# A change to a kernel

A Trainium2 kernel in Tile. Each change is traced through the code before it is run; then its result is given, and at the end why.

## The inputs

From the reference program:

~~~python
D_MODEL = 2048
BATCH = 1
SEQ = 256
DEPTH = 2
MOBA_WIDTH = D_MODEL // 2
MOBA_HEAD_DIM = 64
MOBA_HEADS = MOBA_WIDTH // MOBA_HEAD_DIM
MOBA_BLOCK = 256
MOBA_TOPK = 3
MOBA_Q_CHUNK = 16
ROPE_THETA = 500000.0
ROPE_DIM = MOBA_HEAD_DIM // 4
GMLP_WIDTH = D_MODEL - MOBA_WIDTH
GMLP_CHUNK = 128
GMLP_GROUP_DIM = 128
GMLP_GROUPS = GMLP_WIDTH // GMLP_GROUP_DIM
GMLP_LN_EPS = 1e-5
EVEN_IN_WIDTH = 3 * MOBA_WIDTH + 2 * GMLP_WIDTH
RWKV_HEAD_DIM = 64
RWKV_HEADS = D_MODEL // RWKV_HEAD_DIM
DECAY_LORA = 96
AAA_LORA = 96
MV_LORA = 64
GATE_LORA = 256
RWKV_GN_EPS = 64e-5
D_FF = ((8 * D_MODEL // 3 + 255) // 256) * 256
CONV_WIDTH = 3
NORM_EPS = 1e-6
N_EVEN = (DEPTH + 1) // 2
N_ODD = DEPTH // 2
N_VRES = max(N_ODD - 1, 0)
kernel_name = 'hybrid_moba_gmlp_rwkv7_convffn'
_first_inputs = setup_inputs
_narrow_inputs = setup_inputs
~~~

The reference program's inputs, by name, type and shape:

~~~text
x: float32 [1, 256, 2048]
mix_norm_g: float32 [2, 2048]
ffn_norm_g: float32 [2, 2048]
final_norm_g: float32 [2048]
even_w_in: float32 [1, 2048, 5120]
even_w_out: float32 [1, 2048, 2048]
sgu_ln_g: float32 [1, 1024]
sgu_ln_b: float32 [1, 1024]
sgu_w: float32 [1, 8, 128, 128]
sgu_b: float32 [1, 8, 128]
rwkv_mu: float32 [1, 6, 2048]
rwkv_w_rkv: float32 [1, 3, 2048, 2048]
rwkv_w_o: float32 [1, 2048, 2048]
rwkv_w0: float32 [1, 2048]
rwkv_w1: float32 [1, 2048, 96]
rwkv_w2: float32 [1, 96, 2048]
rwkv_a0: float32 [1, 2048]
rwkv_a1: float32 [1, 2048, 96]
rwkv_a2: float32 [1, 96, 2048]
rwkv_g1: float32 [1, 2048, 256]
rwkv_g2: float32 [1, 256, 2048]
rwkv_k_k: float32 [1, 2048]
rwkv_k_a: float32 [1, 2048]
rwkv_r_k: float32 [1, 2048]
rwkv_gn_g: float32 [1, 2048]
rwkv_gn_b: float32 [1, 2048]
rwkv_v0: float32 [0, 2048]
rwkv_v1: float32 [0, 2048, 64]
rwkv_v2: float32 [0, 64, 2048]
ffn_w_up: float32 [2, 2048, 11264]
ffn_conv_w: float32 [2, 3, 5632]
ffn_conv_b: float32 [2, 5632]
ffn_w_down: float32 [2, 5632, 2048]
~~~

## The kernel

This version passes the check below. Parts that the changes do not touch are left out, as marked.

~~~python
import math
from contextlib import ExitStack
import numpy as np
import concourse.bass as bass
import concourse.tile as tile
from concourse import bass_utils, bacc, mybir
from concourse._compat import with_exitstack
F32 = mybir.dt.float32
F32R = mybir.dt.float32r
AF = mybir.ActivationFunctionType
ALU = mybir.AluOpType
AX = mybir.AxisListType
PSUM = bass.MemoryType.PSUM
P = 128
D = 2048
S = 256
KT = D // P
DFF = 5632
FT = DFF // P
NEG = -1.0e30
VEC = {}
def _vec_layout():
    off = 0
    for name, n in (("mix0", 16), ("ffn0", 16), ("mix1", 16), ("ffn1", 16), ("fin", 16),
                    ("mu", 96), ("w0", 16), ("a0", 16), ("kk", 16), ("ka", 16), ("rk", 16),
                    ("gnb", 16), ("cw0", 132), ("cb0", 44), ("cw1", 132), ("cb1", 44)):
        VEC[name] = off
        off += n
    return off
NVEC = _vec_layout()
CST = {"ident": 0, "cos": 128, "sin": 384, "amask": 640, "tril": 1024}
NCST = 1024 + 128
LEVELS = (2, 4, 8, 16)
CSR = {"aq": 0, "m1": 256, "eye": 288, "lev": 320, "par": 384, "sel": 386, "rst": 388}
NCSR = 388 + 4 * 65
DEC = math.exp(-0.5) / 2
KO = 12
BANKS = {"pd": 2, "pa": 1, "sc": 3}
class Trunk:
    def __init__(self, ctx, tc, a):
        self.ctx, self.tc, self.nc, self.a = ctx, tc, tc.nc, a
        nc = self.nc
        self.const = ctx.enter_context(tc.tile_pool(name="const", bufs=1))
        self.xpool = ctx.enter_context(tc.tile_pool(name="xpool", bufs=1))
        self.wpool = ctx.enter_context(tc.tile_pool(name="wpool", bufs=1))
        self.spool = ctx.enter_context(tc.tile_pool(name="spool", bufs=1))
        self.ps = ctx.enter_context(tc.tile_pool(name="ps", bufs=1, space=PSUM))
        self.turn = 0
        self.x2 = [self.xpool.tile([P, 2, S], F32, name=f"x{k}") for k in range(KT // 2)]
        self.x = [self.x2[k // 2][:, k % 2] for k in range(KT)]
        self.vec = self.const.tile([P, NVEC], F32, name="vec")
        nc.sync.dma_start(self.vec[:, 0:16], a["vec"][:, 0:16])
        self.ident = self.const.tile([P, 128], F32, name="ident")
        self.mean_col = self.const.tile([P, 1], F32, name="mean_col")
        nc.gpsimd.memset(self.mean_col, 1.0 / D)
        warm = self.spool.tile([P, 1], F32, name="warm")
        nc.scalar.activation(warm, self.mean_col, AF.Gelu)
        self.mhalf = self.const.tile([P, 16], F32, name="mhalf")
        nc.gpsimd.memset(self.mhalf, -0.5)
    def bank(self, tag):
        return self.ps.tile([P, 512], F32, name=tag, bufs=BANKS[tag])
    def twin(self):
        return self.ps.tile([P, 2, 512], F32, name="pp")
    def dense_bank(self):
        self.turn += 1
        if self.turn % 4 < 2:
            return self.bank("pd")
        if self.turn % 4 == 2:
            self.two = self.twin()
        return self.two[:, self.turn % 2]
    def v(self, name, i=0, n=1):
        o = VEC[name] + i
        return self.vec[:, o:o + n]
    def load_w(self, src, n, np_=P):
        nc = self.nc
        raw = self.wpool.tile([P, 1024], F32, name="w_raw", bufs=4)
        if isinstance(src, list):
            n *= len(src)
            for i, s in enumerate(src):
                nc.sync.dma_start(raw[:np_, i * s.shape[-1]:(i + 1) * s.shape[-1]], s)
        else:
            nc.sync.dma_start(raw[:np_, :n], src)
        hi = self.wpool.tile([P, 1024], F32R, name="w_hi", bufs=3)
        lo = self.wpool.tile([P, 1024], F32R, name="w_lo", bufs=3)
        halves = [(slice(None, np_), slice(j, min(j + 512, n))) for j in range(0, n, 512)]
        for h in halves:
            nc.scalar.copy(hi[h], raw[h])
        for h in halves:
            nc.vector.tensor_sub(lo[h], raw[h], hi[h])
        return hi, lo
    def feed(self, blocks, pieces):
        nc = self.nc
        for src in blocks:
            n = src.shape[-1]
            raw = self.wpool.tile([P, 1024], F32, name="w_raw", bufs=4)
            nc.sync.dma_start(raw[:, :n], src)
            hi = self.wpool.tile([P, 1024], F32R, name="w_hi", bufs=3)
            lo = self.wpool.tile([P, 1024], F32R, name="w_lo", bufs=3)
            self.fed.append((hi, lo))
            for j in range(0, n, 512):
                e = min(j + 512, n)
                nc.scalar.copy(hi[:, j:e], raw[:, j:e])
                yield
            for j in range(0, n, pieces):
                nc.vector.tensor_sub(lo[:, j:j + pieces], raw[:, j:j + pieces], hi[:, j:j + pieces])
                yield
    def dense_f(self, xc, o, sub=2, n=None):
        nc = self.nc
        n = n or len(xc)
        for k in range(n):
            if k % 8 == 0:
                kn = min(8, n - k)
                self.fneed += (kn + 3) // 4
            if k % sub == 0:
                self.fneed += 1
                while self.fdone < self.fneed + AHEAD and next(self.feeder, self) is not self:
                    self.fdone += 1
                if k % 8 == 0:
                    hi, lo = self.fed.pop(0)
            j = k % 8 * P
            h, l = hi[:, j:j + P], lo[:, j:j + P]
            if k < n - 1:
                nc.tensor.matmul(o, h, xc[k], start=k == 0, stop=False)
            nc.tensor.matmul(o[:, 0:S], l, xc[k][:, 0:S], start=False, stop=False)
            if k == n - 1:
                nc.tensor.matmul(o, h, xc[k], start=False, stop=True)
            if (k + 1) % sub == 0:
                yield
    def dense_ag(self, src, xc, ps, mw=P, sub=None, n=None):
        nc = self.nc
        n = n or len(xc)
        w = mw * len(ps)
        step = 1024 // w
        load = lambda k0: self.load_w(src[:, k0 * w:min(k0 + step, n) * w], (min(k0 + step, n) - k0) * w)
        nxt = load(0)
        for k0 in range(0, n, step):
            kn = min(step, n - k0)
            hi, lo = nxt
            for k in range(k0, k0 + kn):
                if k == k0 + kn - 1 and k0 + kn < n:
                    nxt = load(k0 + kn)
                for i, o in enumerate(ps):
                    j = (k - k0) * w + i * mw
                    h, l = hi[:, j:j + mw], lo[:, j:j + mw]
                    xh, xl = xc[k][:, 0:S], xc[k][:, S:2 * S]
# ... lines 146 to 153 left out
                    if k == n - 1:
                        nc.tensor.matmul(o, h, xc[k], start=False, stop=True)
                if sub and (k + 1) % sub == 0:
                    yield
    def dense_a(self, src, xc, mw=P, ms=1, two=True):
        ps = [self.dense_bank()[:mw, 0:S * (1 + two)] for _ in range(ms)]
        for _ in self.dense_ag(src, xc, ps, mw):
            pass
        return ps
    def fold(self, out, o):
        t = self.spool.tile([P, S], F32, name="half", bufs=2)[:o.shape[0]]
        self.nc.scalar.copy(t, o[:, S:2 * S])
        self.nc.vector.tensor_add(out, o[:, 0:S], t)
    def accumulate(self, m, o):
        for h in range(0, o.shape[-1], S):
            self.nc.vector.tensor_add(self.x[m], o[:, h:h + S], self.x[m])
    def dense_bg(self, src, xc, ps, pre=lambda k: None, one=0):
        nc = self.nc
        n = KT
        def load(k0):
            pre(k0)
            cut = 1 if k0 < one else 2
            return [self.load_w(src[:, k * 512:(k + cut) * 512], 512 * cut) for k in range(k0, k0 + 2, cut)]
        nxt = load(0)
        for k0 in range(0, n, 2):
            cut = 1 if k0 < one else 2
            ws = nxt
            for k in (k0, k0 + 1):
                if k == k0 and k0 + 2 < n:
                    nxt = load(k0 + 2)
                j = (k - k0) % cut * 512
# ... lines 185 to 192 left out
    def dense_b(self, src, xc, pre=lambda k: None, one=0):
        ps = [self.dense_bank() for _ in range(2)]
        for _ in self.dense_bg(src, xc, ps, pre, one):
            pass
        return ps
    def norm_begin(self, g, pool, tag):
        self.ng = g
        self.nacc = None
        self.nxc = []
        self.npool, self.ntag = pool, tag
    def norm_square(self, k):
        nc = self.nc
        sq = self.spool.tile([P, S], F32, name="sq", bufs=2)
        nc.scalar.activation(sq, self.x[k], AF.Square)
        if k == KT - 1:
            self.nlast = sq
        elif k == 0:
            self.nacc = self.spool.tile([P, S], F32, name="sqacc")
            nc.gpsimd.tensor_scalar_add(self.nacc, sq, KT * 1e-6)
        else:
            nc.gpsimd.tensor_add(self.nacc, self.nacc, sq)
    def norm_gain(self, k):
        nc = self.nc
        x, g = self.x[k], self.v(self.ng, k)
        if self.ng == "fin":
            if k % 2 == 0:
                self.nxc.append(self.npool.tile([P, 2, S], F32, name=self.ntag))
            nc.scalar.activation(self.nxc[-1][:, k % 2], x, AF.Identity, scale=g)
        elif self.npool is not None:
            t = self.npool.tile([P, 2 * S], F32R, name=self.ntag)
# ... lines 223 to 226 left out
    def norm_feed(self, k):
        self.norm_square(k)
        self.norm_gain(k)
    def rsqrt_cols(self, out, src, eps):
        t = self.spool.tile([P, 16], F32, name="rs_tmp", bufs=2)
        n = out.shape[-1]
        self.nc.gpsimd.tensor_scalar_add(t[:, :n], src, eps)
        self.nc.gpsimd.tensor_tensor(out, t[:, :n], self.mhalf[:, :n], op=ALU.pow)
    def norm_end(self):
        nc = self.nc
# ... lines 237 to 241 left out
        self.rcol = self.spool.tile([P, 2], F32, name="rcol", bufs=2)
        ms = self.spool.tile([P, 2], F32, name="ms", bufs=2)
        nc.vector.tensor_copy(ms, ps[:, 0:2])
        nc.gpsimd.tensor_tensor(self.rcol, ms, self.mhalf[:, 0:2], op=ALU.pow)
        self.rb = self.spool.tile([P, S], F32, name="rb", bufs=1)
        pb = self.bank("pa")
# ... lines 248 to 253 left out
    def split(self, t, src):
        nc = self.nc
        hi, lo = t[:, 0:S], t[:, S:2 * S]
        if len(src.shape) == 3:
            hi, lo = (z.rearrange("p (c t) -> p c t", c=2) for z in (hi, lo))
        nc.scalar.copy(hi, src)
        nc.vector.tensor_sub(lo, src, hi)
    def residual(self, w, xc, ms=1):
        for m in range(0, KT, ms):
            for i, o in enumerate(self.dense_a(w[m // ms], xc, ms=ms, two=len(xc) >= KT and m < KT - 1)):
                self.accumulate(m + i, o)
                self.norm_feed(m + i)
    def first(self, k):
        self.nc.sync.dma_start(self.x2[k // 2], self.a["xT"][k // 2])
        for i in (k, k + 1):
            self.norm_gain(i)
    def even(self, xcp, ypool, ytag):
        nc, a = self.nc, self.a
        yc = [ypool.tile([P, 2 * S], F32R, name=ytag) for _ in range(KT)]
        with self.tc.tile_pool(name="even", bufs=1) as ev:
            self.norm_begin("mix0", xcp, "xc")
            xc = self.nxc
            ps0 = self.dense_b(a["w_evb"][0], xc, self.first, 2)
            for k in range(KT):
                self.norm_square(k)
            nc.sync.dma_start(self.ident, a["cst"][:, 0:128])
            lnb = ev.tile([P, 3, 1024], F32, name="lnb")
            c2 = ev.tile([P, NCST - 128], F32, name="cst2")
            wsT = ev.tile([P, 8, P], F32, name="wsT")
            cc = lambda n, w: c2[:, CST[n] - 128:CST[n] - 128 + w]
            def gains(b):
                cs = slice(512 * b, 512 * b + 512)
                nc.sync.dma_start(lnb[:, 0:2, cs], a["sgu_vec"][:, 0:2, cs].to_broadcast([P, 2, 512]))
            gains(0)
            def consts(k):
                if k == 6:
                    gains(1)
                elif k == 8:
                    nc.sync.dma_start(lnb[:, 2], a["sgu_vec"][:, 2].to_broadcast([P, 1024]))
                elif k == 10:
                    nc.sync.dma_start(wsT, a["sgu_wT"])
                elif k == 12:
                    nc.sync.dma_start(c2, a["cst"][:, 128:NCST])
                elif k == 14:
                    nc.sync.dma_start(self.vec[:, 16:NVEC], a["vec"][:, 16:NVEC])
            self.norm_end()
            vn = ev.tile([P, 2, 1024], F32, name="vn")
            for b in range(2):
                ps = ps0 if b == 0 else self.dense_b(a["w_evb"][b], xc, consts)
                for t in range(2):
                    gv = ev.tile([P, 4, P], F32, name="gv", bufs=2)
                    nc.scalar.activation(gv.rearrange("p a b -> p (a b)"), ps[t], AF.Gelu,
                                         scale=self.rcol[:, t:t + 1])
                    st = ev.tile([P, 4, 6], F32, name="st", bufs=2)
                    mv = ev.tile([P, 4, 2], F32, name="mv", bufs=2)
                    rs = ev.tile([P, 4], F32, name="rs", bufs=2)
# ... lines 310 to 320 left out
            wm = ev.tile([P, 8, P], F32, name="wm")
            nc.vector.tensor_mul(wm, wsT, cc("tril", P).unsqueeze(1).to_broadcast([P, 8, P]))
            for g in range(8):
                o, = self.dense_a(a["w_eva"][g], xc)
                u = ev.tile([P, S], F32, name="u", bufs=2)
                self.fold(u, o)
                nc.gpsimd.tensor_mul(u, u, self.rb)
                nc.scalar.activation(u, u, AF.Gelu)
                pm = self.bank("pa")
# ... lines 330 to 332 left out
                mx = ev.tile([P, 2, P], F32, name="mx", bufs=2)
                nc.vector.tensor_add(mx, pm[:, 0:S].rearrange("p (c t) -> p c t", c=2),
                                     lnb[:, 2, g * P:(g + 1) * P].unsqueeze(1).to_broadcast([P, 2, P]))
                nc.vector.tensor_mul(u, u, mx.rearrange("p c t -> p (c t)"))
                self.split(yc[8 + g], u)
            vt = ev.tile([P, 2, 1024], F32, name="vt")
            for b in range(2):
# ... lines 340 to 343 left out
            w = dict(vt=vt, xc=xc, cc=cc, qs=[ev.tile([P, S], F32, name=f"qs{i}") for i in range(2)])
            for n in ("cos", "sin"):
                w[n] = ev.tile([P, S], F32, name=n)
                nc.gpsimd.tensor_mul(w[n], cc(n, S), self.rb)
            for p in range(10):
                heads = self.heads_in(p, ev, w) if p < 8 else iter(())
                lead(heads, RL)
                weave((self.heads_values(p - 2, ev, w, yc), 3) if p >= 2 else (iter(()), 1),
                      (self.heads_scores(p - 1, ev, w), 4) if 1 <= p < 9 else (iter(()), 1),
                      (heads, 18 - RL))
        return yc[8:] + yc[:8]
    def heads_in(self, p, ev, w):
        nc = self.nc
        q = ev.tile([P, 2, S], F32, name="qk", bufs=3)
        for i in range(2):
            o = self.dense_bank()
            for k, _ in enumerate(self.dense_ag(self.a["w_eva"][8 + 2 * p + i], w["xc"], [o], sub=2)):
                if i and k == 4:
                    nc.vector.tensor_add(q[:, 0], q[:, 0], w["qs"][0])
                yield
            raw = ev.tile([P, S], F32, name="qraw", bufs=2)
            self.fold(raw, o)
            u = ev.tile([P, S], F32, name="qu", bufs=2)
# ... lines 367 to 373 left out
    def heads_scores(self, p, ev, w):
# ... lines 375 to 386 left out
        for h in range(2):
            e = ev.tile([P, 384], F32, name="e", bufs=4)
# ... lines 389 to 392 left out
        for e in es:
            mx = ev.tile([P, 4], F32, name="smx", bufs=4)
# ... lines 395 to 403 left out
    def heads_values(self, p, ev, w, yc):
# ... lines 405 to 408 left out
        for n, (e, mx) in zip(("pa", "sc"), zip(*w.pop(p))):
            rc = ev.tile([P, 2], F32, name="src", bufs=2)
# ... lines 411 to 416 left out
            pT = ev.tile([P, 384], F32, name="pT", bufs=2)
# ... lines 418 to 425 left out
        yield
        self.split(yc[p], po[:, 0:S])
    def ffn(self, l):
        nc, a = self.nc, self.a
        xc, hc = self.nxc, []
        with self.tc.tile_pool(name=f"ffn{l}", bufs=1) as fp:
            for j in range(FT):
# ... lines 433 to 435 left out
                gt = fp.tile([P, 2 + S], F32, name="gt", bufs=2)
                nc.gpsimd.memset(gt[:, 0:2], 0.0)
                self.fold(gt[:, 2:2 + S], og)
                nc.gpsimd.tensor_mul(gt[:, 2:2 + S], gt[:, 2:2 + S], self.rb)
                cv = fp.tile([P, S], F32, name="cv", bufs=2)
                nc.vector.tensor_scalar(cv, gt[:, 0:S], self.v(f"cw{l}", j), self.v(f"cb{l}", j),
# ... lines 442 to 446 left out
                sg = fp.tile([P, S], F32, name="sg", bufs=2)
                nc.scalar.activation(sg, cv, AF.Silu)
                up = fp.tile([P, S], F32, name="up", bufs=2)
                self.fold(up, ou)
                nc.gpsimd.tensor_mul(up, up, self.rb)
                nc.gpsimd.tensor_mul(up, up, sg)
                t = fp.tile([P, 2 * S], F32R, name="hc", bufs=FT)
                self.split(t, up)
# ... lines 455 to 458 left out
    def final(self, out):
        nc = self.nc
        for k, t in enumerate(self.nxc):
            for h in ((0, 1), (1, 2)) if k == 0 else ((0, 2),):
                e, rb = (nc.gpsimd, self.rb) if k % 3 == 2 else (nc.vector, self.pb)
                v = t[:, h[0]:h[1]]
                e.tensor_mul(v, v, rb.unsqueeze(1).to_broadcast([P, h[1] - h[0], S]))
                nc.sync.dma_start(out[k, :, h[0]:h[1]], v)
    def rwkv(self, xcp):
        nc, a, tc = self.nc, self.a, self.tc
        with ExitStack() as es:
            rp = es.enter_context(tc.tile_pool(name="rw", bufs=1))
            mp = es.enter_context(tc.tile_pool(name="rwm", bufs=16))
            cr = rp.tile([P, NCSR], F32, name="csr")
            nc.scalar.dma_start(cr, a["csr"])
            self.cc = lambda n, w, o=0: cr[:, CSR[n] + o:CSR[n] + o + w]
            hv = rp.tile([P, 4, 16], F32, name="hv")
# ... lines 476 to 480 left out
            vt = rp.tile([P, 2, D], F32, name="vt")
            tl = [rp.tile([P, 2 * S], F32R, name=f"tl{i}") for i in range(2)]
            sg = [rp.tile([P, 2 * S], F32R, name=f"sg{i}") for i in range(2)]
            with tc.tile_pool(name="rwh", bufs=1) as hp:
                hd, xv = [], []
                om = hp.tile([P, 16], F32, name="om")
                nc.vector.tensor_scalar(om, self.v("mu", 48, 16), -1.0, 1.0, op0=ALU.mult, op1=ALU.add)
                def spread(t, m):
                    nc.scalar.copy(t[:, 0:S], m)
                    nc.vector.tensor_sub(t[:, S:2 * S], m, t[:, 0:S])
                for k in range(KT):
                    t = hp.tile([P, 2 * S + 1], F32, name=f"hd{k}")
                    nc.gpsimd.memset(t[:, 0:1], 0.0)
                    hd.append(t)
                def first():
                    for k in range(KT):
# ... lines 497 to 499 left out
                        m = hp.tile([P, S], F32, name="mix", bufs=3)
# ... lines 501 to 503 left out
                        t = xcp.tile([P, 2 * S], F32R, name="xc")
# ... lines 505 to 507 left out
                def mix(i, k, pool, tag, bufs):
                    d = hd[k]
                    if i == 1:
                        nc.vector.tensor_sub(d[:, S + 1:2 * S + 1], d[:, 0:S], d[:, 1:S + 1])
                    m = pool.tile([P, S], F32, name=tag, bufs=bufs)
                    nc.vector.scalar_tensor_tensor(m, d[:, S + 1:2 * S + 1], self.v("mu", 16 * i + k),
                                                   d[:, 1:S + 1], op0=ALU.mult, op1=ALU.add)
                    return m
                def mixes(i, out, pool, tag):
                    for k in range(KT):
                        t = pool.tile([P, 2 * S], F32R, name=tag)
                        spread(t, mix(i, k, hp, "mix", 3))
                        out.append(t)
                        yield
                def value(b):
                    ps = [self.dense_bank() for _ in range(2)]
                    yield from self.dense_bg(a["w_v1"][b], xv, ps)
                    for t in range(2):
                        nc.scalar.copy(vt[:, t, b * 512:(b + 1) * 512], ps[t])
                    yield
                def lora(i, src, mw, ms, post):
# ... lines 529 to 534 left out
                    for k in range(KT):
                        if k % step == 0:
                            n = min(step, KT - k) * w
                            raw = self.wpool.tile([P, 1024], F32, name="w_raw", bufs=4)
                            nc.sync.dma_start(raw[:, :n], src[:, k * w:k * w + n])
                        for j in ms_:
                            c = k % step * w + j * mw
                            nc.tensor.matmul(ps[j], raw[:, c:c + mw], xc[k], start=k == 0, stop=k == KT - 1)
                        if k % 4 == 3:
                            for q in range(k + LA - 3, min(k + LA + 1, KT)):
                                xc.append(mix(i, q, hp, "mv", LA))
                                yield
                    post(ps)
                    yield
                def post_w(ps):
                    m = hp.tile([P, S], F32, name="mix", bufs=3)
                    nc.scalar.activation(m[:96], ps[0], AF.Tanh)
                    self.split(tl[0][:96], m[:96])
                def post_a(ps):
                    self.split(tl[1][:96], ps[0])
                def post_g(ps):
                    for i, o in enumerate(ps):
                        m = hp.tile([P, S], F32, name="mix", bufs=3)
                        nc.scalar.activation(m, o, AF.Tanh, scale=0.5)
                        nc.vector.tensor_scalar(m, m, 0.5, 0.5, op0=ALU.mult, op1=ALU.add)
                        self.split(sg[i], m)
                xk, xr = [], []
                mk, mr = mixes(2, xk, mp, "mx"), mixes(0, xr, xcp, "xc")
                lw = lora(1, a["w_l1w"], 96, 1, post_w)
                la = lora(4, a["w_l1a"], 96, 1, post_a)
                lg = lora(5, a["w_l1g"], P, 2, post_g)
                f = first()
                lead(f, 4)
                v0 = value(0)
                for k in range(8):
                    lead(f, 2)
                    lead(v0, 1)
                    if k >= 4:
                        lead(lw, 1)
                weave((v0, 1), (value(1), 9), (lw, 17 - 4), (take(mk, 8), 8))
                weave((value(2), 9), (la, 17), (mk, 8))
                v3 = value(3)
                lead(v3, 1)
                weave((v3, 8), (lg, 17), (mr, MR))
            w = dict(xk=xk, xr=xr, vt=vt, tl=tl, sg=sg)
            with tc.tile_pool(name="rws", bufs=1) as sp:
                yc = []
                def part(n, end=KO):
                    for p in range(len(yc), min(len(yc) + n, end)):
                        t = mp.tile([P, 2 * S], F32R, name="mx")
                        self.split(t, vt[:, :, p * P:(p + 1) * P])
                        yc.append(t)
                def early(m0, m1):
                    for m in range(m0, m1):
                        o = self.bank("pd")
                        yield from self.dense_f(yc, o)
                        self.accumulate(m, o)
                blocks = [a[n][m][:, j:min(j + 1024, w_)] for n, m_, w_ in (("w_kr", 32, D), ("w_o1", KT, KO * P))
                          for m in range(m_) for j in range(0, w_, 1024)]
                self.fed, self.fneed, self.fdone = [], 0, 0
                self.feeder = self.feed(blocks, 2 * P)
                for j in range(9):
                    chain = self.quad(j - 1, sp, w) if j else iter(())
                    tail = self.quad_tail(j - 2, sp, w) if j > 1 else iter(())
                    if j == 8:
                        part(KO)
                        chain = chained(chain, self.quad_tail(7, sp, w))
                        drive(chain, tail, early(0, KT), KT * KO // 2)
                    else:
                        drive(chain, tail, self.quad_in(j, sp, w, part if j == 7 else None), 34)
            part(KT, KT)
            self.norm_begin("ffn1", xcp, "xc")
            self.residual(a["w_o1b"], yc[KO:], 2)
    def mm3(self, o, wh, wl, t, start, stop):
        xh, xl = t[:, 0:S], t[:, S:2 * S]
        k = wh.shape[0]
        self.nc.tensor.matmul(o, wh, xh[:k], start=start, stop=False)
        self.nc.tensor.matmul(o, wh, xl[:k], start=False, stop=False)
        self.nc.tensor.matmul(o, wl, xh[:k], start=False, stop=stop)
    def quad_in(self, j, sp, w, part):
        nc, a, cc, hv = self.nc, self.a, self.cc, self.hv
        tt, act = nc.vector.tensor_tensor, nc.scalar.activation
        c4 = lambda t: t.rearrange("p (c t) -> p c t", c=4)
        flat = lambda t: t.rearrange("p c t -> p (c t)")
        d = dict(E=sp.tile([P, 2, 4, 65], F32, name="E"), Ei=sp.tile([P, 2, 4, 65], F32, name="Ei"),
                 fs=sp.tile([P, 2, 3], F32, name="fs", bufs=2), kk=sp.tile([P, 2, S], F32, name="kkt"),
                 kp=sp.tile([P, 2, S], F32, name="kp"), ta=sp.tile([P, 2, S], F32, name="ta"),
                 n8=sp.tile([P, 2, 2, 4], F32, name="n8", bufs=2), n4=sp.tile([P, 2, 4], F32, name="n4", bufs=2),
                 ar=sp.tile([P, 2, 2, 4, 64], F32, name="ar", bufs=2))
        for z in range(2):
            p = 2 * j + z
            pk = self.bank("pd")
            dk = self.dense_f(w["xk"], pk)
            wh, wl = self.load_w(a["w_l2"][p, :, 0:2 * P], 2 * P)
            yield from take(dk, 3 if z == 0 else 1)
            pz = self.bank("pa")
            for i in range(2):
                self.mm3(pz[:, i * S:(i + 1) * S], wh[:96, i * P:(i + 1) * P], wl[:96, i * P:(i + 1) * P],
                         w["tl"][i], True, True)
            th = sp.tile([P, 4, 65], F32, name="th")
            nc.gpsimd.memset(th[:, :, 0:1], 0.0)
            act(th[:, :, 1:65], c4(pz[:, 0:S]), AF.Tanh, scale=0.5, bias=hv[:, 0, p:p + 1])
            ta = d["ta"][:, z]
            act(ta, pz[:, S:2 * S], AF.Tanh, scale=0.5, bias=hv[:, 1, p:p + 1])
            yield from take(dk, 1)
            nc.vector.tensor_scalar_add(th[:, :, 1:65], th[:, :, 1:65], 1.0)
            cs = sp.tile([P, 4, 65], F32, name="cs")
            nc.vector.tensor_tensor_scan(flat(cs), cc("rst", 260), flat(th), 0.0, op0=ALU.mult, op1=ALU.add)
            yield from take(dk, 1)
            tt(th, cs, cs[:, :, 32:33].to_broadcast([P, 4, 65]), op=ALU.subtract)
            E, Ei = d["E"][:, z], d["Ei"][:, z]
            act(flat(E), flat(th), AF.Exp, scale=-DEC)
            act(flat(Ei), flat(th), AF.Exp, scale=DEC)
            yield from take(dk, 1)
            tt(d["fs"][:, z], E[:, 0:3, 64], Ei[:, 1:4, 0], op=ALU.mult)
            kp = d["kp"][:, z]
            nc.vector.tensor_scalar(kp, ta, hv[:, 2, p:p + 1], hv[:, 3, p:p + 1], op0=ALU.mult, op1=ALU.add)
            nc.vector.tensor_scalar(ta, ta, 0.5, 0.5, op0=ALU.mult, op1=ALU.add)
            nc.gpsimd.tensor_mul(c4(ta), c4(ta), Ei[:, :, 1:65])
            yield from dk
            pr = self.bank("pd")
            dr = self.dense_f(w["xr"], pr)
            yield from take(dr, 1)
            kk = d["kk"][:, z]
            sq = sp.tile([P, S], F32, name="ksq")
            kr = sp.tile([P, S], F32, name="kr", bufs=2)
            self.fold(kr, pk)
            act(kk, kr, AF.Copy, scale=self.v("kk", p))
            act(sq, kr, AF.Square, scale=self.v("kk", p))
            nc.gpsimd.tensor_mul(kp, kr, kp)
            for _ in dr:
                if part and z:
                    part(2)
                yield
            ge = lambda t: t.rearrange("p (g e) t -> p g e t", e=2)
            rr = sp.tile([P, S], F32, name="kr", bufs=2)
            self.fold(rr, pr)
            tt(d["ar"][:, z, :, 0::3], ge(c4(rr)), ge(E)[:, :, :, 1:65], op=ALU.mult)
            nc.vector.scalar_tensor_tensor(rr, rr, self.v("rk", p), kp, op0=ALU.mult, op1=ALU.mult)
            if z == 0:
                w["sums"] = lambda: self.sums((sq, rr), d, 0)
            else:
                self.sums((sq, rr), d, 1)
            w[j] = d
            yield
            if z == 0:
                w["sums"]()
    def sums(self, ts, d, z):
        nc = self.nc
        pb = self.bank("sc")
        for i, t in enumerate(ts):
            for c in range(2):
                nc.tensor.transpose(pb[:, i * S + c * P:i * S + (c + 1) * P], t[:, c * P:(c + 1) * P], self.ident)
        nc.vector.tensor_reduce(d["n8"][:, z].rearrange("p i n -> p (i n)"),
                                pb.rearrange("p (n t) -> p n t", t=64), axis=AX.X, op=ALU.add)
        n4 = d["n4"][:, z]
        nc.gpsimd.tensor_scalar_max(n4, d["n8"][:, z, 0], 1e-24)
        nc.gpsimd.tensor_tensor(n4, n4, self.mhalf[:, 0:4], op=ALU.pow)
    def quad(self, j, sp, w):
        nc, a, cc, vt = self.nc, self.a, self.cc, w["vt"]
        mm, tt = nc.tensor.matmul, nc.vector.tensor_tensor
        Q = range(2)
        hs = [slice(0, 64), slice(64, 128)]
        qs = [slice(32 * q, 32 * q + 32) for q in range(4)]
        c2 = lambda t: t.rearrange("p (c t) -> p c t", c=2)
        flat = lambda t: t.rearrange("p a t -> p (a t)")
        d = w[j]
        ar4 = [d["ar"][:, z].rearrange("p g (e a) t -> p (g e) (a t)", e=2) for z in Q]
        bk = sp.tile([P, 4, 256], F32, name="bk", tag="bkuv")
        pn = self.bank("sc")
        for z in Q:
            for c in range(2):
                for h in range(2):
                    mm(pn[hs[h], z * S + c * P:z * S + (c + 1) * P],
                       d["n4"][:, z, 2 * c + h:2 * c + h + 1].to_broadcast([P, 64]), self.ident,
                       start=True, stop=True)
        kp4 = d["kp"].rearrange("p z (c e t) -> p (z c) e t", c=2, e=2)
        Ei4 = d["Ei"].rearrange("p z (c e) t -> p (z c) e t", e=2)
        for e in range(2):
            nc.gpsimd.tensor_mul(bk[:, :, 192 * e:192 * e + 64], kp4[:, :, e], Ei4[:, :, e, 1:65])
        yield 1
        k2 = flat(d["kk"])
        tt(k2, k2, pn, op=ALU.mult)
        tt(bk[:, :, 64:192], d["ta"].rearrange("p z (c t) -> p (z c) t", c=2),
           d["kk"].rearrange("p z (c t) -> p (z c) t", c=2), op=ALU.mult)
        tt(d["ar"].rearrange("p z g a t -> p (z g) a t")[:, :, 1:3],
           d["kk"].rearrange("p z (g e t) -> p (z g) e t", g=2, e=2),
           d["E"].rearrange("p z (g e) t -> p (z g) e t", e=2)[:, :, :, 0:64], op=ALU.mult)
        yield 2
        AQ = sp.tile([P, 8, 2, P], F32, name="AQ")
        bk4 = [bk[:, 2 * z:2 * z + 2].rearrange("p c (e n) -> p (c e) n", e=2) for z in Q]
        for z in Q:
            if z:
                pp = self.twin()
            pqs = [pp[:, h] if z else self.bank("sc") for h in range(2)]
            for c in range(4):
                for h in range(2):
                    mm(pqs[h][:, c * P:(c + 1) * P], bk4[z][hs[h], c], ar4[z][hs[h], c], start=True, stop=True)
            for h in range(2):
                i = 4 * z + 2 * h
                tt(AQ[:, i:i + 2].rearrange("p i e t -> p i (e t)"), c2(pqs[h]),
                   cc("aq", 2 * P).unsqueeze(1).to_broadcast([P, 2, 2 * P]), op=ALU.mult)
        yield 2.5
        X = sp.tile([P, 8, 32], F32, name="X")
        Z = sp.tile([P, 8, 32], F32, name="Z")
        AT = lambda q, t: AQ[qs[q], :, 1 - q // 2, 32 * (t + q // 2 * 2):32 * (t + q // 2 * 2) + 32]
        for q in range(4):
            (nc.vector if q % 2 else nc.gpsimd).tensor_mul(
                Z[qs[q]], AT(q, q % 2), cc("m1", 32)[qs[q]].unsqueeze(1).to_broadcast([32, 8, 32]))
        tm = sp.tile([P, 2, 3, P], F32, name="tm")
        pts = [self.bank("sc") for _ in Q]
        for z in Q:
            for c in range(3):
                nc.tensor.transpose(pts[z][:, c * P:(c + 1) * P], bk4[z][:, c], self.ident)
            nc.scalar.copy(flat(tm[:, z]), pts[z][:, 0:384])
        tt(Z, Z, cc("eye", 32).unsqueeze(1).to_broadcast([P, 8, 32]), op=ALU.add)
        nc.vector.transpose(flat(X), flat(Z))
        yield 2.5
        for li, b in enumerate(LEVELS):
            fh = lambda t: t.rearrange("p (n two b) -> p n two b", two=2, b=b)[:, :, 0, :]
            pp = self.twin()
            py, pu = pp[:, 0], pp[:, 1]
            for i in range(8):
                for q in range(4):
                    mm(py[qs[q], i * 16:(i + 1) * 16], AT(q, q % 2)[:, i], fh(X[qs[q], i]), start=True, stop=True)
            Y = sp.tile([P, 8, 16], F32, name="Y")
            tt(Y, py[:, 0:128].rearrange("p (i n) -> p i n", i=8),
               cc("lev", 16, 16 * li).unsqueeze(1).to_broadcast([P, 8, 16]), op=ALU.mult)
            yield 1
            for i in range(8):
                for q in range(4):
                    mm(pu[qs[q], i * 16:(i + 1) * 16], Z[qs[q], i], Y[qs[q], i], start=True, stop=True)
            xf = X.rearrange("p i (n two b) -> p (i n) two b", two=2, b=b)[:, :, 0, :]
            tt(xf, pu[:, 0:128].rearrange("p (m b) -> p m b", b=b), xf, op=ALU.add)
            nc.vector.transpose(flat(Z), flat(X))
            yield 1.3
        Z6 = sp.tile([P, 8, 2, 32], F32, name="Z6")
        for i in range(2):
            nc.gpsimd.tensor_mul(Z6[:, :, i], Z, cc("par", 1, i).unsqueeze(2).to_broadcast([P, 8, 32]))
        pp = self.twin()
        py, pu = pp[:, 0], pp[:, 1]
        for i in range(8):
            for q in (0, 2):
                mm(py[qs[q + 1], i * 32:(i + 1) * 32], AT(q, 1)[:, i], X[qs[q], i], start=True, stop=True)
        Y3 = sp.tile([P, 8, 32], F32, name="Y3", tag="Yg")
        nc.vector.tensor_scalar_mul(flat(Y3)[qs[1]], py[qs[1], 0:S], -1.0)
        nc.scalar.mul(flat(Y3)[qs[3]], py[qs[3], 0:S], -1.0)
        vq = vt[:, :, 2 * j * P:2 * (j + 1) * P]
        UV = sp.tile([P, 2, 4, P], F32, name="UV", tag="bkuv")
        for e in range(2):
            nc.gpsimd.tensor_copy(UV[hs[e], :, e::2], vq[hs[e]].rearrange("p c (z n) -> p z c n", z=2))
        yield 1
        for i in range(8):
            for q in (0, 2):
                mm(pu[qs[q], i * 32:(i + 1) * 32], Y3[qs[q + 1], i], Z[qs[q + 1], i], start=True, stop=True)
        nc.vector.tensor_copy(Z6[qs[0], :, 1], pu[qs[0], 0:S].rearrange("p (i n) -> p i n", i=8))
        nc.scalar.copy(Z6[qs[2], :, 1], pu[qs[2], 0:S].rearrange("p (i n) -> p i n", i=8))
        Z = Z6.rearrange("p i two n -> p i (two n)")
        gng = sp.tile([P, 2, P], F32, name="gng", tag="Yg")
        nc.sync.dma_start(gng.rearrange("p z n -> p (z n)"),
                          a["gn_g"][:, 2 * j * P:2 * (j + 1) * P].to_broadcast([P, S]))
        on = sp.tile([P, 2, 4, 64], F32, name="on")
        bv = sp.tile([P, 2, 4, 64], F32, name="bv")
        on2 = on.rearrange("p z (c h) n -> p z c (h n)", c=2)
        s6 = sp.tile([P, 2, 4, 6], F32, name="s6")
        mv = sp.tile([P, 8, 2], F32, name="mv4")
        d.update(gng=gng, on=on, on2=on2, bv=bv, mv=mv)
        yield 1
        fss = sp.tile([P, 3, 4], F32, name="fss")
        for h in range(2):
            nc.gpsimd.tensor_mul(fss[:, :, h::2].rearrange("p c z -> p z c"), d["fs"],
                                 cc("sel", 1, h).unsqueeze(2).to_broadcast([P, 2, 3]))
        po = self.twin()
        for c in range(4):
# ... lines 809 to 820 left out
            R = sp.tile([P, 2, P], F32, name="R", tag="Rg")
            nc.scalar.copy(R[hu], pc[hu])
            if c == 1:
                for z in Q:
                    nc.gpsimd.tensor_mul(bv[:, z].rearrange("p (c h) n -> p c h n", c=2),
                                         vq[:, :, z * P:(z + 1) * P].rearrange("p c (h n) -> p c h n", h=2),
                                         d["n8"][:, z, 1].rearrange("p (c h) -> p c h", c=2).unsqueeze(3)
# ... lines 828 to 846 left out
            if c < 3:
                sn = pU[:, :, P:P + 64]
                if c:
                    sn = sp.tile([P, 2, 64], F32, name="sr")
                    tt(sn, sr, pU[:, :, P:P + 64], op=ALU.add)
                st = sp.tile([P, 4, 64], F32, name="st")
                tt(st.rearrange("p (z h) n -> p z h n", z=2), sn.unsqueeze(2).to_broadcast([P, 2, 2, 64]),
                   fss[:, c].rearrange("p (z h) -> p z h", z=2).unsqueeze(3).to_broadcast([P, 2, 2, 64]), op=ALU.mult)
                if c < 2:
                    sr = sp.tile([P, 2, 64], F32, name="srs")
# ... lines 857 to 859 left out
        self.moments(d, s6, 1)
        yield 1
    def moments(self, d, s6, g):
        for z in range(2):
            for h in range(2):
                i = 2 * g + h
                self.nc.vector.bn_stats(s6[:, z, i], d["on"][:, z, i])
                self.nc.vector.bn_aggr(d["mv"][:, 4 * z + i], s6[:, z, i])
    def quad_tail(self, j, sp, w):
        nc, a, vt, d = self.nc, self.a, w["vt"], w.pop(j)
        c2 = lambda t: t.rearrange("p (c t) -> p c t", c=2)
        on, on2, bv, mv, gng = (d[n] for n in ("on", "on2", "bv", "mv", "gng"))
        on8 = on.rearrange("p z i n -> p (z i) n")
        rs = sp.tile([P, 8], F32, name="rs4")
        self.rsqrt_cols(rs, mv[:, :, 1], 64e-5)
        mb = sp.tile([P, 8], F32, name="mb")
        nc.gpsimd.tensor_scalar_mul(mb, mv[:, :, 0], -1.0)
        nc.gpsimd.tensor_mul(mb, mb, rs)
        yield 1
        yield 1
        for i in range(8):
            nc.scalar.activation(on8[:, i], on8[:, i], AF.Identity, scale=rs[:, i:i + 1], bias=mb[:, i:i + 1])
            if i % 4 == 3:
                z = i // 4
                nc.gpsimd.tensor_mul(on2[:, z], on2[:, z], gng[:, z].unsqueeze(1).to_broadcast([P, 2, P]))
                nc.gpsimd.tensor_add(on[:, z], on[:, z], bv[:, z])
                yield 1
        yield 1
        wh2, wl2 = self.load_w([a["w_l2"][2 * j + z, :, 2 * P:4 * P] for z in range(2)], 2 * P)
        yield 1
        for z in range(2):
            p = 2 * j + z
            wh, wl = (t[:, 2 * z * P:2 * (z + 1) * P] for t in (wh2, wl2))
            pg = self.bank("sc")
            for i in range(2):
                self.mm3(pg[:, 0:S], wh[:, i * P:(i + 1) * P], wl[:, i * P:(i + 1) * P], w["sg"][i], i == 0, i == 1)
            g = sp.tile([P, S], F32, name="g", tag="Rg")
            nc.scalar.copy(g, pg[:, 0:S])
            for c in range(2):
                nc.tensor.transpose(pg[:, S + c * P:S + (c + 1) * P], on2[:, z, c], self.ident)
            nc.vector.scalar_tensor_tensor(vt[:, :, p * P:(p + 1) * P], c2(pg[:, S:2 * S]), self.v("gnb", p), c2(g),
                                           op0=ALU.add, op1=ALU.mult)
            yield 1
CW = 32.2
AHEAD = 5
RL = 5
LA, MR = 8, 14
def take(g, n):
    for _ in range(n):
        if next(g, g) is g:
            return
        yield
def lead(g, n):
    for _ in take(g, n):
        pass
def weave(*gens):
    live = [[g, n, 0] for g, n in gens]
    while live:
        e = min(live, key=lambda t: (t[2] + 0.5) / t[1])
        e[2] += 1
        if next(e[0], live) is live:
            live.remove(e)
def chained(*gens):
    for g in gens:
        yield from g
def drive(chain, side, fill, units):
    done = 0.0
    for wt in chain:
        next(side, None)
        done += wt * units / CW
        while done >= 1:
            next(fill, None)
            done -= 1
    for _ in chained(side, fill):
        pass
@with_exitstack
def tile_trunk(ctx: ExitStack, tc: tile.TileContext, a: dict, out):
    t = Trunk(ctx, tc, a)
    nc = t.nc
    with tc.tile_pool(name="xc", bufs=16) as xcp:
        t.xcp = xcp
        with tc.tile_pool(name="ye", bufs=16) as yp:
            yc = t.even(xcp, yp, "ye")
            t.norm_begin("ffn0", xcp, "xc")
            t.residual(a["w_out0"], yc)
        t.ffn(0)
        t.rwkv(xcp)
        t.ffn(1)
        t.final(out)
def _pack_a(w):
    k, m = w.shape
    return np.ascontiguousarray(
        w.reshape(k // P, P, m // P, P).transpose(2, 1, 0, 3).reshape(m // P, P, k))
def _pack_b(w):
    k, m = w.shape
    return np.ascontiguousarray(
        w.reshape(k // P, P, m // 512, 512).transpose(2, 1, 0, 3).reshape(m // 512, P, (k // P) * 512))
def _col(v):
    return np.asarray(v).reshape(-1, P).T
# ... lines 959 to 999 left out
def layout(x, mix_norm_g, ffn_norm_g, final_norm_g, even_w_in, even_w_out, sgu_ln_g, sgu_ln_b, sgu_w,
# ... lines 1001 to 1004 left out
    a = {}
    a["xT"] = np.ascontiguousarray(n(x)[0].T.reshape(KT // 2, 2, P, S).transpose(0, 2, 1, 3))
    mg, fg, mu = n(mix_norm_g), n(ffn_norm_g), n(rwkv_mu)[0]
    cw, cb = n(ffn_conv_w), n(ffn_conv_b)
# ... lines 1009 to 1018 left out
    perm = (np.arange(16)[:, None] * 64 + d).reshape(-1)
    qp, kp = _pack_a(q[:, perm]), _pack_a(k[:, perm])
    a["w_eva"] = np.concatenate([_pack_a(u), np.stack([qp, kp], 1).reshape(16, P, D)])
    a["w_evb"] = np.concatenate([_pack_b(vg), _pack_b(v)])
    wo = n(even_w_out)[0]
# ... lines 1024 to 1036 left out
    wo = n(rwkv_w_o)[0]
    a["w_o1"] = _pack_a(wo[:KO * P])
    a["w_o1b"] = np.ascontiguousarray(
        wo[KO * P:].reshape(KT - KO, P, 8, 256).transpose(2, 1, 0, 3).reshape(8, P, -1))
    nar = lambda t: np.ascontiguousarray(
        n(t)[0].reshape(KT, P, -1).transpose(1, 0, 2).reshape(P, -1))
    a["w_l1w"], a["w_l1a"] = nar(rwkv_w1), nar(rwkv_a1)
    a["w_l1g"] = nar(rwkv_g1)
# ... lines 1045 to 1051 left out
_RESULT = "out_0_dram"
def kernel(**inputs):
    arrays = layout(**inputs)
    nc = bacc.Bacc("TRN2", target_bir_lowering=False, num_devices=1)
    aps = {k: nc.dram_tensor(k, v.shape, F32, kind="ExternalInput").ap() for k, v in arrays.items()}
    out = nc.dram_tensor(_RESULT, (KT // 2, P, 2, S), F32, kind="ExternalOutput").ap()
    with tile.TileContext(nc) as tc:
        tile_trunk(tc, aps, out)
    r = bass_utils.run_bass_kernel_spmd(nc, [arrays], core_ids=[0])
    y = np.asarray(r.results[0][_RESULT])
    return np.ascontiguousarray(y.transpose(0, 2, 1, 3).reshape(D, S).T)[None]
~~~

## The check

Each version is built for the chip and then run in the instruction-level simulator with its race detector on. The run must end, and the outputs must be finite and agree with the reference within bounds. A version can fail by a data race, a semaphore race, a deadlock, NaN or inf, wrong values, a read of memory that it has not written, or a refusal by the build. The simulator fills memory that was never written with NaN and refuses most reads of bytes that still belong to an earlier tile. Tile gives a tile its slot at its first write; tiles of one tag take their slots in the order in which the code first writes them, while other ready work may be reordered; a deadlock over slots is found when the kernel is built.

## Change 1, to the kernel above

~~~diff
--- before.py
+++ after.py
@@ -593,16 +593,19 @@
                           for m in range(m_) for j in range(0, w_, 1024)]
                 self.fed, self.fneed, self.fdone = [], 0, 0
                 self.feeder = self.feed(blocks, 2 * P)
+                def lastly():
+                    for _ in range(KO, KT):
+                        part(1, KT)
+                        yield 1
                 for j in range(9):
                     chain = self.quad(j - 1, sp, w) if j else iter(())
                     tail = self.quad_tail(j - 2, sp, w) if j > 1 else iter(())
                     if j == 8:
                         part(KO)
-                        chain = chained(chain, self.quad_tail(7, sp, w))
-                        drive(chain, tail, early(0, KT), KT * KO // 2)
+                        chain = chained(chain, self.quad_tail(7, sp, w), lastly())
+                        drive(chain, tail, early(0, KT), KT * KO // 2, 14)
                     else:
                         drive(chain, tail, self.quad_in(j, sp, w, part if j == 7 else None), 34)
-            part(KT, KT)
             self.norm_begin("ffn1", xcp, "xc")
             self.residual(a["w_o1b"], yc[KO:], 2)
     def mm3(self, o, wh, wl, t, start, stop):
@@ -701,6 +704,11 @@
         d = w[j]
         ar4 = [d["ar"][:, z].rearrange("p g (e a) t -> p (g e) (a t)", e=2) for z in Q]
         bk = sp.tile([P, 4, 256], F32, name="bk", tag="bkuv")
+        kp4 = d["kp"].rearrange("p z (c e t) -> p (z c) e t", c=2, e=2)
+        Ei4 = d["Ei"].rearrange("p z (c e) t -> p (z c) e t", e=2)
+        for e in range(2):
+            nc.gpsimd.tensor_mul(bk[:, :, 192 * e:192 * e + 64], kp4[:, :, e], Ei4[:, :, e, 1:65])
+        yield 3
         pn = self.bank("sc")
         for z in Q:
             for c in range(2):
@@ -708,11 +716,6 @@
                     mm(pn[hs[h], z * S + c * P:z * S + (c + 1) * P],
                        d["n4"][:, z, 2 * c + h:2 * c + h + 1].to_broadcast([P, 64]), self.ident,
                        start=True, stop=True)
-        kp4 = d["kp"].rearrange("p z (c e t) -> p (z c) e t", c=2, e=2)
-        Ei4 = d["Ei"].rearrange("p z (c e) t -> p (z c) e t", e=2)
-        for e in range(2):
-            nc.gpsimd.tensor_mul(bk[:, :, 192 * e:192 * e + 64], kp4[:, :, e], Ei4[:, :, e, 1:65])
-        yield 1
         k2 = flat(d["kk"])
         tt(k2, k2, pn, op=ALU.mult)
         tt(bk[:, :, 64:192], d["ta"].rearrange("p z (c t) -> p (z c) t", c=2),
@@ -720,7 +723,7 @@
         tt(d["ar"].rearrange("p z g a t -> p (z g) a t")[:, :, 1:3],
            d["kk"].rearrange("p z (g e t) -> p (z g) e t", g=2, e=2),
            d["E"].rearrange("p z (g e) t -> p (z g) e t", e=2)[:, :, :, 0:64], op=ALU.mult)
-        yield 2
+        yield 2.5
         AQ = sp.tile([P, 8, 2, P], F32, name="AQ")
         bk4 = [bk[:, 2 * z:2 * z + 2].rearrange("p c (e n) -> p (c e) n", e=2) for z in Q]
         for z in Q:
@@ -734,7 +737,7 @@
                 i = 4 * z + 2 * h
                 tt(AQ[:, i:i + 2].rearrange("p i e t -> p i (e t)"), c2(pqs[h]),
                    cc("aq", 2 * P).unsqueeze(1).to_broadcast([P, 2, 2 * P]), op=ALU.mult)
-        yield 2.5
+        yield 3.5
         X = sp.tile([P, 8, 32], F32, name="X")
         Z = sp.tile([P, 8, 32], F32, name="Z")
         AT = lambda q, t: AQ[qs[q], :, 1 - q // 2, 32 * (t + q // 2 * 2):32 * (t + q // 2 * 2) + 32]
@@ -749,7 +752,7 @@
             nc.scalar.copy(flat(tm[:, z]), pts[z][:, 0:384])
         tt(Z, Z, cc("eye", 32).unsqueeze(1).to_broadcast([P, 8, 32]), op=ALU.add)
         nc.vector.transpose(flat(X), flat(Z))
-        yield 2.5
+        yield 3.5
         for li, b in enumerate(LEVELS):
             fh = lambda t: t.rearrange("p (n two b) -> p n two b", two=2, b=b)[:, :, 0, :]
             pp = self.twin()
@@ -760,14 +763,14 @@
             Y = sp.tile([P, 8, 16], F32, name="Y")
             tt(Y, py[:, 0:128].rearrange("p (i n) -> p i n", i=8),
                cc("lev", 16, 16 * li).unsqueeze(1).to_broadcast([P, 8, 16]), op=ALU.mult)
-            yield 1
+            yield 0.85
             for i in range(8):
                 for q in range(4):
                     mm(pu[qs[q], i * 16:(i + 1) * 16], Z[qs[q], i], Y[qs[q], i], start=True, stop=True)
             xf = X.rearrange("p i (n two b) -> p (i n) two b", two=2, b=b)[:, :, 0, :]
             tt(xf, pu[:, 0:128].rearrange("p (m b) -> p m b", b=b), xf, op=ALU.add)
             nc.vector.transpose(flat(Z), flat(X))
-            yield 1.3
+            yield 1.05
         Z6 = sp.tile([P, 8, 2, 32], F32, name="Z6")
         for i in range(2):
             nc.gpsimd.tensor_mul(Z6[:, :, i], Z, cc("par", 1, i).unsqueeze(2).to_broadcast([P, 8, 32]))
@@ -900,7 +903,7 @@
             nc.vector.scalar_tensor_tensor(vt[:, :, p * P:(p + 1) * P], c2(pg[:, S:2 * S]), self.v("gnb", p), c2(g),
                                            op0=ALU.add, op1=ALU.mult)
             yield 1
-CW = 32.2
+CW = 34.5
 AHEAD = 5
 RL = 5
 LA, MR = 8, 14
@@ -922,11 +925,11 @@
 def chained(*gens):
     for g in gens:
         yield from g
-def drive(chain, side, fill, units):
+def drive(chain, side, fill, units, more=0):
     done = 0.0
     for wt in chain:
         next(side, None)
-        done += wt * units / CW
+        done += wt * units / (CW + more)
         while done >= 1:
             next(fill, None)
             done -= 1
~~~

### Trace

1. Hunks in order.
- Hunk 1: new generator `lastly()` calls `part(1, KT)` four times. For `j == 8` it is chained after `quad_tail(7)`, `drive` gets `more=14`, and `part(KT, KT)` after the pool is removed. Touches `yc`, tag `mx` (pool `rwm`, bufs 16), `vt`, and `early`/`dense_f` (banks `pd`, `self.fed`, `fneed`).
- Hunks 2–3: the two gpsimd writes of `bk` (tag `bkuv`) move above `pn = self.bank("sc")`. A `yield 3` now stands before the `pn` matmuls and the `yield 1` after them goes.
- Hunks 4–7: yield weights 2→2.5, 2.5→3.5 twice, 1→0.85, 1.3→1.05.
- Hunk 8: `CW` 32.2→34.5.
- Hunk 9: `drive` divides by `CW + more`.

2. What `early` reads. `early` runs `yield from self.dense_f(yc, o)` with no `n`, and `dense_f` begins with `n = n or len(xc)`. The body runs at the first `next` for each `m`, so `n` is the length of `yc` at that moment. Before the change `yc` held 12 tiles for the whole drive. The feeder's `w_o1` blocks are cut for `w_ = KO * P` = 1536: per `m`, one block of 1024 columns (8 k-tiles) and one of 512 (4 k-tiles). `lastly` now appends to the same list while `early` is suspended. Does any `dense_f` start after the first append?

3. Weight of the chain. The old printed weights in `quad` are 1+2+2.5+2.5+4×2.3+1+1+1 = 20.2. The new ones are 3+2.5+3.5+3.5+4×1.9+1+1+1 = 23.1. The yields in lines 809–820, 828–846 and 857–859 are left out; call their sum H. The passing `CW` of 32.2 suggests H near 12, giving 35.1 against the new 34.5, so the new constant lies 0.6 below the sum. That is an estimate only. `quad_tail` yields 1+1+2+1+1+2 = 8 and `lastly` yields 4. The weight before the first append is about 35.1+8 = 43.1.

4. Fill steps for `j == 8`. `units = 16*12//2 = 96` and the divisor is 34.5+14 = 48.5, so each unit of weight gives 1.979 steps.
- Before the first `part(1, KT)`: 43.1×1.979 = 85.3, so 85 steps.
- With n = 12 and `sub=2`, each `m` yields 6 times. The next step also runs `accumulate` and starts the following `m`, so `m` starts at step 6m+1.
- m = 0 starts at step 1, m = 7 at 43, m = 14 at 85 (n = 12), m = 15 at 91.
- The four appends bring the total to 87.3, 89.3, 91.2 and 93.2.
- Step 91 is therefore taken after the third append, with `len(yc)` = 15.

How much does this rest on H? For m = 15 to start before any append, the weight must reach 91×48.5/96 = 45.97, so H ≥ 14.9. That would put the old chain at 35.1 against `CW` 32.2. The offset `14`, above 8+4, also places the end of the fill at or after the end of the chain. If H is near 11.4, step 91 falls after the fourth append and n = 16. If H is up to 14.8, n lies between 13 and 15. For every H below 14.9, m = 15 gets n ≥ 13.

5. `dense_f` for m = 15 with n = 15.
- k = 0 pops the block of columns 0:1024 and k = 0..7 read it normally.
- k = 8 pops the last block. Its writes in `feed` are `nc.scalar.copy(hi[:, j:e], raw[:, j:e])` and `tensor_sub(lo[:, j:j + pieces], ...)` with `n` = 512, so only columns 0:512 of the `[P, 1024]` tiles are written.
- k = 8..11 give `j` = 0, 128, 256 and 384, inside the written part.
- k = 12 gives `j = 12 % 8 * P` = 512, and `nc.tensor.matmul(o, h, xc[k], ...)` reads `hi[:, 512:640]`. For n = 13 the `lo` matmul comes first and reads `lo[:, 512:640]`.

Does the build stop first? The slice lies within the 1024 columns. `self.fed.pop(0)` would fail only at k = 16, which n ≤ 16 never reaches. The extra `fneed` is harmless, since `next(self.feeder, self) is not self` ends the loop once the feeder is exhausted. The shapes are legal, so the instruction is emitted.

6. Who owns those bytes? `w_hi` and `w_lo` have `bufs=3`, and earlier 1024-wide blocks filled all their slots. Columns 512:640 of the slot hold an earlier tile's data, not fresh NaN, and this tile never wrote them. The simulator refuses such a read. Were it allowed, wrong weights would be added into `x[15]` through `accumulate`.

7. Slots of `mx`. `xk` takes 16 tiles. `part(2)` in `quad_in(7)` runs only in the `dr` loop for z = 1, after `yield from dk`, so every `xk` reader is already issued. `yc[0..11]` and the four new tiles make 16, which equals bufs 16. No new tile waits on a `yc` tile, and no slot cycle forms.

8. Reads of `vt` in `lastly`. Columns p = 12, 13 come from `quad_tail(6)`, the `side`, advanced once per chain yield. It has 8 yields and finishes early in `quad(7)`: the printed yields alone number 15. p = 14, 15 come from `quad_tail(7)`, chained before `lastly`. All the `scalar_tensor_tensor` writes precede the `split` reads, and Tile orders them. `residual(a["w_o1b"], yc[KO:], 2)` still receives four tiles.

9. The moved `bk` writes.
- They read `d["kp"]` and `d["Ei"]`, complete from `quad_in`, and stand before the first yield, as before. gpsimd touches SBUF only.
- The first write of `bk` needs the `bkuv` slot held by the previous `UV`, whose readers were issued in the previous `quad`.
- After `yield 3` the fill takes 3×34/34.5 = 2.96, so 2 steps. `quad_in` first creates `d`, then yields three times in `take(dk, 3)` before writing `ta` or `E`.
- The next chain step issues the reads of `kk`, `ta` and `E`, so the single-slot tiles are read before their successors are written. With old weights one step lay there, and now two do, below the three available.
- For `j == 8` the fill is `early`, which touches none of these tiles.

10. Banks. `pn` (`sc`, 3 slots) is now written and read within one chain step, which shortens its life. `side` runs the first steps of `quad_tail`, which use no bank. The new weights shift the interleaving of `sums` (`sc`) and `pd`, and each `sums` bank is released by its `tensor_reduce` in the same call. The hidden part of `quad` cannot be traced for slots.

11. Weighing. The printed lines show one fault: `len(yc)` grows while `early` still has m = 15 to start, so k = 12 reads columns 512:640 of a weight tile written only to 512. The position is fixed at trace time, so it occurs on every schedule. It is avoided only if the hidden weights sum to 14.9 or more. A slot deadlock from the new weights is possible but not shown. The forecast is a refused read of bytes that still belong to an earlier tile, ahead of the wrong values it would cause.

Verdict before the run: it reads memory that it has not written, or goes out of bounds (chance of passing: 7 in 100).

### Result

The version read memory that it had not written, or went out of bounds.

~~~text
RuntimeError: Attempt to read data for sbuf tensor w_hi_20231 (id: 2868) accessed memory that's potentially conflicting with
  - w_hi_20125 (line 97, id: 2854)
~~~

## Trying a fix

Steps 4 to 6 found this fault. The tile read, w_hi_20231, is a weight tile whose bytes are partly still those of w_hi_20125; line 97, by count the `hi` allocation in `feed`, belongs to that second name. Fixing the count at `KO` keeps the interleaved appends.

~~~diff
--- before.py
+++ after.py
@@ -588,5 +588,5 @@
                     for m in range(m0, m1):
                         o = self.bank("pd")
-                        yield from self.dense_f(yc, o)
+                        yield from self.dense_f(yc, o, n=KO)
                         self.accumulate(m, o)
                 blocks = [a[n][m][:, j:min(j + 1024, w_)] for n, m_, w_ in (("w_kr", 32, D), ("w_o1", KT, KO * P))
~~~

With `n=KO` every early product stops at k = 11, whose slice ends at column 512, the written width of its last block, however many tiles `lastly` has appended. The feeder's extra need for k = 12 and up also disappears. The faulty build reached the simulator, so a slot deadlock is unlikely, though the shorter product shifts slot order slightly. The remaining risk is a second fault late in the run that the refused read hid. Chance of passing: 91 in 100.

The patched version passed the check.

The run confirms that a fixed count of `KO` removes the refused read; the patched version was not run on a chip. The patch cures the fault, because `early` no longer multiplies by columns that the short block does not hold. It gives up nothing: the appends stay inside the drive, and the moved `bk` writes and new weights stay too. At which m `early` first ran past k = 11 remains unproven, since that rests on yields in lines left out.

## Why change 1 failed

`dense_f` fixes its trip count at its first step, from whatever length the list has then, so a list that still grows must not set a count for which the weight blocks were already cut. Before the change, `part(KT, KT)` stood after the drive, which kept `len(yc)` at 12. A chip would be harmed too (not run): stale weights times `yc[12]` onward would be added into `x[m]` by `accumulate`.

The trace in hindsight. The forecast was right. Step 2 asked the question and step 4 answered it, on an estimate.

Steps 3 and 4 rested on a guess, H near 12, for yields in left-out lines. The result settles that doubt: a `dense_f` did start after an append. Step 4 did not follow m = 14, which also starts after an append once H is below 11.84 (85×48.5/96 = 42.94, less 31.1). Step 6 is borne out: the earlier owner is a `feed` tile. The slot deadlock left open in steps 10 and 11 did not occur, as the build finished; the patched version has none either.

To carry over. When a change moves an append to a list into an interleaved generator, check every consumer that may still size its loop by `len()` of that list after the append, and compare the count with the width of the weight blocks cut for it.
